# A change to a kernel

A Trainium2 kernel in Tile. Each change is traced through the code before it is run; then its result is given, and at the end why.

## The inputs

From the reference program:

~~~python
D_MODEL = 2048
BATCH = 1
SEQ = 512
DEPTH = 1
CHUNK = 64
Q_BLOCK = 128
HEAD_DIM = 64
N_HEADS_DIFF = D_MODEL // (4 * HEAD_DIM)
N_HEADS_SB = D_MODEL // (4 * HEAD_DIM)
N_HEADS_CH = D_MODEL // (4 * HEAD_DIM)
DIFF_WIDTH = N_HEADS_DIFF * 2 * HEAD_DIM
SB_WIDTH = N_HEADS_SB * HEAD_DIM
CH_WIDTH = N_HEADS_CH * HEAD_DIM
MIX_WIDTH = DIFF_WIDTH + SB_WIDTH + CH_WIDTH
QKV_WIDTH = 3 * MIX_WIDTH
LEFT_CHUNKS = 8
BAND = (LEFT_CHUNKS + 1) * CHUNK
MAX_REL = 128
N_REL = (CHUNK - 1) + MAX_REL + 1
D_FF = 5632
CONV_WIDTH = 3
NORM_EPS = 1e-6
SUBLN_EPS = 1e-5
kernel_name = 'hybrid_chunk_causal_diff_sb_band_encoder'
_drawn_inputs = setup_inputs
def setup_inputs(seed: int = 0) -> dict:
    key = jax.random.key(seed)
    ks = jax.random.split(key, 20)
    def nrm(k, shape, scale):
        return jax.random.normal(k, shape, jnp.float32) * scale
    def gain(k, shape):
        return 1.0 + nrm(k, shape, 0.05)
    return {
        'x': nrm(ks[0], (BATCH, SEQ, D_MODEL), 1.0),
        'attn_norm': gain(ks[1], (DEPTH, D_MODEL)),
        'w_qkv': nrm(ks[2], (DEPTH, D_MODEL, QKV_WIDTH), D_MODEL ** -0.5),
        'lambda_q1': nrm(ks[3], (DEPTH, HEAD_DIM), 0.1),
        'lambda_k1': nrm(ks[4], (DEPTH, HEAD_DIM), 0.1),
        'lambda_q2': nrm(ks[5], (DEPTH, HEAD_DIM), 0.1),
        'lambda_k2': nrm(ks[6], (DEPTH, HEAD_DIM), 0.1),
        'diff_subln': gain(ks[7], (DEPTH, 2 * HEAD_DIM)),
        'sb_norm': gain(ks[8], (DEPTH, N_HEADS_SB, HEAD_DIM)),
        'rel_bias': nrm(ks[9], (DEPTH, N_HEADS_CH, N_REL), 0.2),
        'ch_norm': gain(ks[10], (DEPTH, N_HEADS_CH, HEAD_DIM)),
        'w_o': nrm(ks[11], (DEPTH, MIX_WIDTH, D_MODEL), MIX_WIDTH ** -0.5),
        'ffn_norm': gain(ks[12], (DEPTH, D_MODEL)),
        'w_gate': nrm(ks[13], (DEPTH, D_MODEL, D_FF), D_MODEL ** -0.5),
        'w_up': nrm(ks[14], (DEPTH, D_MODEL, D_FF), D_MODEL ** -0.5),
        'conv_w': nrm(ks[15], (DEPTH, CONV_WIDTH, D_FF), CONV_WIDTH ** -0.5),
        'conv_b': nrm(ks[16], (DEPTH, D_FF), 0.02),
        'w_down': nrm(ks[17], (DEPTH, D_FF, D_MODEL), D_FF ** -0.5),
        'final_norm': gain(ks[18], (D_MODEL,)),
    }
def setup_inputs(seed=0):
    import zlib
    import numpy as np
    out = dict(_drawn_inputs(seed))
    spreads = {}
    factors = {'lambda_q1': 4.379,
     'lambda_k1': 3.175,
     'lambda_q2': 64.0,
     'sb_norm': 2.939,
     'ch_norm': 2.73,
     'conv_b': 6.856,
     'diff_subln': 4.242,
     'ffn_norm': 3.115}
    for name, (base, spread) in spreads.items():
        noise = np.random.default_rng([zlib.crc32(name.encode()), seed]).standard_normal(out[name].shape)
        drawn = base * np.exp(spread * noise) if base else spread * noise
        out[name] = jnp.asarray(drawn.astype(out[name].dtype))
    for name, factor in factors.items():
        out[name] = (out[name] * factor).astype(out[name].dtype)
    return out
~~~

## The kernel

This version passes the check below. Parts that the changes do not touch are left out, as marked.

~~~python
from contextlib import ExitStack
import concourse.bass as bass
import concourse.tile as tile
from concourse import mybir
from concourse.masks import make_identity
from concourse._compat import with_exitstack
F32 = mybir.dt.float32
F32R = mybir.dt.float32r
AF = mybir.ActivationFunctionType
ALU = mybir.AluOpType
PSUM = bass.MemoryType.PSUM
DRAM = bass.MemoryType.DRAM
P = 128
S = 512
D = 2048
KT = D // P
NB = S // P
HD = 64
NFT = 44
CH = 4
NCH = NFT // CH
NSEV = 32
NEG = -3.0e38
FAR = -(2.0**127)
SB_WAIT = 28
NORM_EPS = 1e-6
SUBLN_EPS = 1e-5
LAM_INIT = 0.2
WID = [512, 384, 256, 128]
OFF = [128, 640, 1024, 0]
TRI = 1280
PAD = 128
C_AN, C_FN, C_LN, C_CB, C_CW, C_SUB, C_SB, C_CH, C_END = 0, 16, 32, 48, 92, 224, 225, 229, 233
@with_exitstack
def trunk(ctx, tc, xT, wqkv, wo, wo15, wgu, wd, par, lam4, rel, out):
# ... lines 36 to 38 left out
    const = ctx.enter_context(tc.tile_pool(name="const", bufs=1))
    wraw = ctx.enter_context(tc.tile_pool(name="wraw", bufs=2))
    wspl = ctx.enter_context(tc.tile_pool(name="wspl", bufs=3))
    big = ctx.enter_context(tc.tile_pool(name="big", bufs=1))
    dram = ctx.enter_context(tc.tile_pool(name="dram", bufs=1, space=DRAM))
    ps_acc = ctx.enter_context(tc.tile_pool(name="ps_acc", bufs=4, space=PSUM))
    ps_att = ctx.enter_context(tc.tile_pool(name="ps_att", bufs=4, space=PSUM))
    def split(hi, lo, src):
        a = act.copy(out=hi, in_=src)
        d = dve.tensor_tensor(out=lo, in0=src, in1=hi.bitcast(F32), op=ALU.subtract)
        return a.ins, d.ins
    def mm3(o, l, r, start, stop, on=False):
        for i, (x, y) in enumerate(((0, 1), (1, 0), (0, 0))):
            pe.matmul(o, l[x], r[y], start=start and i == 0, stop=stop and i == 2, skip_group_check=on)
    def load_unit(src, to=None):
        raw = wraw.tile([P, 2048], F32, tag="raw", name="raw")
        sync.dma_start(raw, src)
        halves = []
        for h in range(2):
            if to is None:
                wh = wspl.tile([P, 1024], F32R, tag="wh", name="wh")
                wl = wspl.tile([P, 1024], F32R, tag="wl", name="wl")
# ... lines 61 to 65 left out
    def acc_bank(name="acc"):
        return ps_acc.tile([P, S], F32, tag="acc", name=name)
    def att_bank(name="att"):
        return ps_att.tile([P, S], F32, tag="att", name=name)
    def rsqrt(dst, ssq, n, eps, tmp, key, bufs=6, tag="t2"):
        w = ssq.shape[-1]
        v = tmp.tile([P, S], F32, tag=tag, name=f"v_{key}", bufs=bufs)[:, 0:w]
        dve.tensor_scalar(out=v, in0=ssq, scalar1=1.0 / n, scalar2=eps, op0=ALU.mult, op1=ALU.add)
        y = tmp.tile([P, S], F32, tag=tag, name=f"y_{key}", bufs=bufs)[:, 0:w]
        act.activation(y, v, AF.Ln)
        act.activation(y, y, AF.Exp, scale=-0.5)
        q = tmp.tile([P, S], F32, tag=tag, name=f"q_{key}", bufs=bufs)[:, 0:w]
        act.activation(q, y, AF.Square)
        dve.scalar_tensor_tensor(out=q, in0=q, scalar=-0.5, in1=v, op0=ALU.mult, op1=ALU.mult)
        dst = q if dst is None else dst
        dve.scalar_tensor_tensor(out=dst, in0=q, scalar=1.5, in1=y, op0=ALU.add, op1=ALU.mult)
        return dst
    pt = const.tile([P, C_END], F32, name="pt")
    act.dma_start(pt, par)
    act.preload_act_table_set("natural_log_exp_and_others")
    y_dram = dram.tile([P, KT, S], F32, name="y_dram")
    x_dram = dram.tile([P, KT, S], F32, name="x_dram")
    ab_dram = dram.tile([P, 2, NSEV, S // 2], F32, name="ab_dram")
    t_dram = dram.tile([P, 4, NSEV // 2, S // 2], F32, name="t_dram")
    a_dram = dram.tile([P, NFT - NSEV, S], F32, name="a_dram")
    s_dram = [dram.tile([P, 2048], F32, name=f"s_dram{i}") for i in range(4)]
    c_dram = [dram.tile([P, NB, D], F32, name=f"c_dram{i}") for i in range(NSEV // 16)]
    b_dram = dram.tile([P, KT // 2, 4, S // 2], F32, name="b_dram")
    def feature_tiles(tag, name, dtype=F32R):
        pairs = [big.tile([P, 2, S], dtype, tag=f"{tag}{j}", name=f"{name}{j}") for j in range(KT // 2)]
        return [t[:, i, :] for t in pairs for i in range(2)]
    hh, hl = feature_tiles("bh", "hh"), feature_tiles("bl", "hl")
    rs1 = const.tile([P, S], F32, tag="rs", name="rs1")
    rs1c = const.tile([P, NB], F32, name="rs1c")
    nlam = const.tile([P, 1], F32, name="nlam")
    subg = const.tile([P, 1], F32, name="subg")
    ident = const.tile([P, P], F32, name="ident")
    ones_r = const.tile([P, P], F32R, name="ones_r")
    ones = ones_r.bitcast(F32)
    pair1 = const.tile([P, P], F32R, name="pair1")
    def part(h, k):
        return h[0][k], h[1][k]
    h1 = (hh, hl)
    def project_T(halves, h, dst, ks=range(KT), first=0, last=KT - 1):
        for k in ks:
            wh, wl = halves[k // 8]
            c = (k % 8) * P
            mm3(dst, (wh[:, c : c + P], wl[:, c : c + P]), part(h, k), k == first, k == last)
    def start_up(tmp, places, load_next):
        units = [[], []]
        xs = []
        def load_w(u, h, piece=0, pieces=1):
            if h == piece == 0:
                raw[0] = wraw.tile([P, 2048], F32, tag="raw", name="raw")
            if piece == 0:
                wh = wspl.tile([P, 1024], F32R, tag="wh", name="wh")
                wl = wspl.tile([P, 1024], F32R, tag="wl", name="wl")
                units[u].append((wh, wl))
            wh, wl = units[u][h]
            n = 1024 // pieces
            src, dst = slice(h * 1024 + piece * n, h * 1024 + (piece + 1) * n), slice(piece * n, (piece + 1) * n)
            sync.dma_start(raw[0][:, src], wqkv[u, :, src])
            split(wh[:, dst], wl[:, dst], raw[0][:, src])
        def split_x(j, i):
            k = 2 * j + i
            gain = pt[:, C_AN + k : C_AN + k + 1]
            act.activation(hh[k], xs[j][:, i, :], AF.Copy, scale=gain)
            dve.scalar_tensor_tensor(
                out=hl[k], in0=xs[j][:, i, :], scalar=gain, in1=hh[k].bitcast(F32), op0=ALU.mult, op1=ALU.subtract
            )
        raw = [None]
        ssum = tmp.tile([P, S], F32, tag="t2", name="ssum")
        for j in range(KT // 2):
            pool_, tag = places[j]
            xs.append(pool_.tile([P, 2, S], F32, tag=tag, name="xin"))
# ... lines 141 to 160 left out
    def input_scale(tmp, ssum):
        ssq = att_bank("ssq1")
        pe.matmul(ssq, ones, ssum, start=True, stop=True)
        rsqrt(rs1, ssq, D, NORM_EPS, tmp, "n1")
    def input_scale_columns():
        tr = att_bank("tr1")
        for i in range(NB):
            pe.transpose(out=tr[:, i * P : (i + 1) * P], in_=rs1[:, i * P : (i + 1) * P], identity=ident)
        dve.tensor_copy(rs1c, tr.rearrange("p (i t) -> p i t", t=P)[:, :, 0])
    def constants(tmp, khigh):
# ... lines 171 to 177 left out
        dist = tmp.tile([P, S], F32, tag="bias", name="dist", bufs=2)
# ... lines 179 to 182 left out
        scr = tmp.tile([P, S], F32, tag="t2", name="scr")
# ... lines 184 to 195 left out
    with ExitStack() as actx:
        qk = actx.enter_context(tc.tile_pool(name="qk", bufs=2))
        vp = actx.enter_context(tc.tile_pool(name="vp", bufs=4))
        tmp = actx.enter_context(tc.tile_pool(name="tmp", bufs=6))
        f5 = actx.enter_context(tc.tile_pool(name="f5", bufs=4))
        r10 = actx.enter_context(tc.tile_pool(name="r10", bufs=2))
        sm = actx.enter_context(tc.tile_pool(name="sm", bufs=3))
        LO, HI = slice(0, HD), slice(HD, P)
        khp = actx.enter_context(tc.tile_pool(name="khp", bufs=1))
        khigh = [khp.tile([P, S], F32R, tag=f"kh{c}", name=f"kh{c}") for c in range(2)]
        def values_unit(m, s, banks, halves):
            for kk in range(8):
                k = 8 * s + kk
# ... lines 209 to 221 left out
        def values_out(m, banks):
            vs = []
            for g in range(2):
                if m < 4:
                    v = vp.tile([P, 2, NB, P], F32R, tag="v", name="v")
                    vs.append((v[:, 0], v[:, 1]))
                else:
                    v = vp.tile([P, NB, 5 * HD], F32R, tag="v", name="vv")
# ... lines 230 to 250 left out
        def project_head(n, nxt):
            u = HEADS_AT + 2 * n
            q_bank, k_bank = acc_bank("q"), acc_bank("k")
            for j, bank in enumerate((q_bank, k_bank)):
# ... lines 255 to 258 left out
                f = tmp.tile([P, S], F32, tag="t2", name="f")
                scale = HD**-0.5 if j == 0 else 1.0
                dve.scalar_tensor_tensor(out=f, in0=bank, scalar=scale, in1=rs1, op0=ALU.mult, op1=ALU.mult)
                a0 = qk.tile([P, S], F32R, tag=f"a0{j}", name=f"a0{j}")
                a1 = qk.tile([P, S], F32R, tag=f"a1{j}", name=f"a1{j}")
# ... lines 264 to 281 left out
        def parts():
            ts = [r10.tile([P, PAD + TRI], F32R, tag=t, name=t) for t in ("rh", "rl")]
            for t in ts:
                pool.memset(t[:, 0:PAD].bitcast(F32), 0.0)
            return [t[:, PAD:] for t in ts], [t for t in ts]
        def by_key(p, j):
            return (p[:, 0 : 2 * P], 2) if j == NB - 1 else (p[:, PAD + OFF[j] : PAD + OFF[j] + WID[j]], j)
        def block_scores(qkh, c, i, bank, strict=False):
            q, k, kh = qkh
            qt, kt = slice(i * P, (i + 1) * P), slice(0, max(i + 1, 2) * P)
            pe.matmul(bank[:, kt], q[c][:, qt], k[c][:, kt], start=True, stop=False)
            pe.matmul(bank[:, kt], q[c][:, qt], kh[c][:, kt], start=False, stop=not strict)
            if strict:
                w = P if i == 0 else 2 * P
                kt = slice((i + 1) * P - w, (i + 1) * P)
                pe.matmul(bank[:, kt], far[0], far[1][:, 2 * P - w :], start=False, stop=True)
        UOFF = [0, 128, 384, 768]
        def softmax_block(qkh, c, i, bias, dst, sums, n):
# ... lines 300 to 302 left out
            mx = sm.tile([P, 1], F32, tag="mx", name="mx")
# ... lines 304 to 315 left out
        def transposed(w):
            (ph, pl), p = parts()
            for j in reversed(range(NB)):
                bank = att_bank("tr")
                for i in range(j, NB):
                    o = UOFF[i] + j * P
                    pe.transpose(out=bank[:, (i - j) * P : (i - j + 1) * P], in_=w[:, o : o + P], identity=ident)
                t = slice(OFF[j], OFF[j] + WID[j])
                split(ph[:, t], pl[:, t], bank[:, 0 : WID[j]])
                yield 1
            return p
        def values_pair(c, v, p, c_tile, o):
            bank = att_bank("pv")
            first, second = (slice(3 * HD, 5 * HD), slice(2 * HD, 4 * HD)) if c == 0 else (slice(0, P), slice(HD, 3 * HD))
            for j in range(NB):
                (ph, i), (pl, _) = by_key(p[0], j), by_key(p[1], j)
                pe.matmul(bank[:, i * P : S], v[:, j, second], pl, start=j == 0, stop=False)
                pe.matmul(bank[:, i * P : S], v[:, j, first], ph, start=False, stop=j == NB - 1)
            rows, other = ((LO, HI), (HI, LO))[c]
            act.copy(out=c_tile[rows], in_=bank[other])
            dve.tensor_tensor(out=o[rows], in0=bank[rows], in1=c_tile[rows], op=ALU.add)
        def finish(o, summer, n, eps, gain, slot):
            sq = tmp.tile([P, S], F32, tag="t2", name="osq")
            act.activation(sq, o, AF.Square)
            sh = tmp.tile([P, S], F32R, tag="t2", name="osh")
            sl = tmp.tile([P, S], F32R, tag="t2", name="osl")
# ... lines 342 to 346 left out
            rs = rsqrt(None, bank, n, eps, tmp, "o")
            def last():
                split(y1[0][slot], y1[1][slot], o)
            dve.scalar_tensor_tensor(out=o, in0=o, scalar=gain, in1=rs, op0=ALU.mult, op1=ALU.mult)
# ... lines 351 to 362 left out
        def o_tile():
            return tmp.tile([P, S], F32, tag="t2", name="o")
        def diff_head(h, qkh, vs):
            bias = bias_diff
            dve.tensor_scalar(out=bias, in0=bias, scalar1=0.5, scalar2=None, op0=ALU.mult)
            w = f5.tile([P, TRI], F32, tag="f5", name="w")
            for i in reversed(range(NB)):
                n = (i + 1) * P
                pr = f5.tile([P, 2, S], F32, tag="f5", name="pr")
                sums = sm.tile([P, 2], F32, tag="sums", name="sums")
                for c in range(2):
                    softmax_block(qkh, c, i, bias, pr[:, c, 0:n], sums, c)
                r = sm.tile([P, 2], F32, tag="r", name="r")
# ... lines 376 to 400 left out
        def pair_out(vs, p0, p1, gain, slot):
            v = vs()
            o, ct = o_tile(), tmp.tile([P, S], F32, tag="t2", name="ct")
            values_pair(0, v, p0, ct, o)
            yield 2
            values_pair(1, v, p1, ct, o)
            yield 1
            yield from finish(o, pair1, HD, NORM_EPS, gain, slot)
        def chunk_pair(p, qkh, vs):
            ws = []
            for c in range(2):
                bias = tmp.tile([P, S], F32, tag="bias", name="rbias", bufs=2)
                pool.dma_start(bias, rel[2 * p + c])
                dve.memset(bias[0:HD, S - HD : S], NEG)
                w = f5.tile([P, TRI], F32, tag="f5", name="w")
                ws.append(w)
                for i in reversed(range(NB)):
                    n = (i + 1) * P
                    sums = sm.tile([P, 2], F32, tag="sums", name="sums")
                    t = w[:, UOFF[i] : UOFF[i] + n]
                    softmax_block(qkh, c, i, bias, t, sums, 0)
                    r = sm.tile([P, 2], F32, tag="r", name="r")
                    dve.reciprocal(r[:, 0:1], sums[:, 0:1])
                    dve.tensor_scalar(out=t, in0=t, scalar1=r[:, 0:1], scalar2=None, op0=ALU.mult)
                    yield 2
            yield 3
            p0 = yield from transposed(ws[0])
            yield 1
            p1 = yield from transposed(ws[1])
            yield 1
            yield from pair_out(vs, p0, p1, pt[:, C_CH + p : C_CH + p + 1], 12 + p)
        def stick_pair(p, qkh, vs):
            zs = []
            for c in range(2):
                z = f5.tile([P, TRI], F32, tag="f5", name="z")
                zs.append(z)
                for i in reversed(range(NB)):
                    w = (i + 1) * P
                    bank = att_bank("z")
                    block_scores(qkh, c, i, bank, True)
                    act.copy(out=z[:, UOFF[i] : UOFF[i] + w], in_=bank[:, 0:w])
                    yield 1
                l = f5.tile([P, TRI], F32, tag="f5", name="l")
# ... lines 444 to 454 left out
            yield 6
            p1 = yield from transposed(zs[1])
            yield 1
            yield from pair_out(vs, p0, p1, pt[:, C_SB + p : C_SB + p + 1], 8 + p)
        TOTAL = {diff_head: 30, stick_pair: 33 + SB_WAIT, chunk_pair: 39}
        NH, HEADS_AT = 16, 16
        ready, vtiles, pending, far = {}, {}, [], []
        def far_masks():
            t = tmp.tile([P, S], F32R, tag="bias", name="far", bufs=2)
            b = tmp.tile([P, S], F32, tag="t2", name="diagonal")
# ... lines 465 to 477 left out
        def unit_order():
            yield from (HEADS_AT, HEADS_AT + 1)
            for n in range(NH):
                if n + 1 < NH:
                    yield from (HEADS_AT + 2 * n + 2, HEADS_AT + 2 * n + 3)
                if n + 2 < NH:
                    yield n + 2
        def load_last():
            raw = wraw.tile([P, 4, P], F32, tag="raw", name="wlast")
            sync.dma_start(raw, wo15)
            wh = wspl.tile([P, 4, P], F32R, tag="wh", name="whl")
            wl = wspl.tile([P, 4, P], F32R, tag="wl", name="wll")
            split(wh, wl, raw)
            return wh, wl
        order = [wqkv[u] for u in unit_order()] + [wo[m] for m in range(KT)]
        order.insert(-12, None)
        ahead = []
        def load_next():
            if order:
                src = order.pop(0)
                ahead.append(load_last() if src is None else load_unit(src))
        def nxt():
            load_next()
            return ahead.pop(0)
        def head(n):
            f, i = ((diff_head, n), (stick_pair, n - 8), (chunk_pair, n - 12))[(n >= 8) + (n >= 12)]
            return f(i, ready.pop(n), lambda: vtiles[n // 2][n % 2]), TOTAL[f]
        def following(n):
            yield from project_head(n + 1, nxt)
            m, s = (n + 2) // 2, n % 2
            if s == 0:
                vbanks[:] = [acc_bank("v0"), acc_bank("v1")]
            yield from values_unit(m, s, vbanks, nxt())
            if s == 1:
                vtiles[m] = values_out(m, vbanks)
        def weave(n, others, count, lead=0, slack=0, last=True):
            att, total = head(n)
            done, emitted = 0, lead
            for _ in range(lead):
                next(others)
            for w in att:
                done += w
                while emitted < count and (emitted - lead) * (total + slack) < done * (count - lead):
                    emitted += 1
                    next(others, None)
            for _ in others if last else ():
                pass
        def load_y(k, n):
            yi = wraw.tile([P, 4, S], F32, tag="raw", name="yi")
            sync.dma_start(yi[:, 0:n, :], y_dram[:, k : k + n, :])
            for i in range(n):
                split(y1[0][k + i], y1[1][k + i], yi[:, i, :])
        def first_outputs():
            last = project_head(NH - 1, nxt)
            for _ in range(2 * KT):
                next(last)
                yield
            y1[:] = feature_tiles("bh", "yh"), feature_tiles("bl", "yl")
            load_y(0, 4)
            for _ in last:
                pass
            for u in range(4):
                halves = nxt()
                if u < 2:
                    wo_banks.extend([acc_bank("wo"), acc_bank("wo")])
                for k4 in range(8 * (u // 2), 8 * (u // 2) + 8, 4):
                    if u == 0:
                        load_y(k4 + 4, 4)
                    if u == 1 and k4 == 4:
                        load_y(12, 2)
                        pending.pop(0)()
                    for h in range(2):
                        for k in range(k4, min(k4 + 4, KT - 1)):
                            project_T([halves[h]] * 2, y1, wo_banks[u % 2 * 2 + h], (k,))
                            yield
        wo_banks = []
        vbanks = [acc_bank("v0"), acc_bank("v1")]
        v_first, ssum1 = start_up(tmp, [(f5, "f5")] * 4 + [(r10, "rh"), (r10, "rl")] * 2, load_next)
        for s in range(2):
            for _ in values_unit(0, s, vbanks, v_first[s]):
                pass
        first = project_head(0, nxt)
        for _ in range(KT):
            next(first)
        bias_diff = constants(tmp, khigh)
        input_scale(tmp, ssum1)
        for _ in first:
            pass
        input_scale_columns()
        vtiles[0] = values_out(0, vbanks)
        for n in range(NH - 2):
            if n == 7:
                far_masks()
            weave(n, following(n), 48, 8 if n == 0 else 0)
        last = first_outputs()
        weave(NH - 2, last, 46, last=False)
        weave(NH - 1, last, 46, 2, 14)
        pending.pop(0)()
        whl, wll = nxt()
        for m in range(4):
            mm3(wo_banks[m], (whl[:, m, :], wll[:, m, :]), part(y1, KT - 1), False, True)
    rs2 = const.tile([P, S], F32, tag="rs", name="rs2")
    h2p = ctx.enter_context(tc.tile_pool(name="h2p", bufs=1))
    ssum2 = h2p.tile([P, S], F32, tag="ssum", name="ssum2")
    h2 = []
    for n in "hl":
        pairs = [h2p.tile([P, 2, S], F32R, tag=f"h2{n}{j}", name=f"h2{n}{j}") for j in range(KT // 2)]
        h2.append([t[:, i, :] for t in pairs for i in range(2)])
    with ExitStack() as actx:
        st = actx.enter_context(tc.tile_pool(name="st2", bufs=3))
        def residual(m, bank):
            xr = st.tile([P, S], F32, tag="xr", name="xr")
# ... lines 590 to 592 left out
            xg = st.tile([P, S], F32, tag="t2", name="xg2")
            dve.tensor_scalar(
                out=xg, in0=xr, scalar1=pt[:, C_FN + m : C_FN + m + 1], scalar2=None, op0=ALU.mult
            )
            split(h2[0][m], h2[1][m], xg)
            sq = st.tile([P, S], F32, tag="t2", name="sq2")
            act.activation(sq, xr, AF.Square)
            if m == 0:
                pool.tensor_copy(ssum2, sq)
            else:
                pool.tensor_tensor(out=ssum2, in0=ssum2, in1=sq, op=ALU.add)
        for m in range(KT):
            if m < 4:
                bank = wo_banks[m]
# ... lines 607 to 610 left out
    with ExitStack() as actx:
        r4 = actx.enter_context(tc.tile_pool(name="r4", bufs=5))
        fp = actx.enter_context(tc.tile_pool(name="fp", bufs=2))
        gp = actx.enter_context(tc.tile_pool(name="gp", bufs=2))
        HS = S // 2
        def convolved(f, g):
            cv = fp.tile([P, S], F32, tag="cv", name="cv", bufs=1)
# ... lines 618 to 625 left out
            for t in (1, 0):
                dve.scalar_tensor_tensor(
# ... lines 628 to 630 left out
                    in1=cv,
                    op0=ALU.mult,
                    op1=ALU.add,
                )
            return cv, act.activation(cv, cv, AF.Silu).ins
        def new_g():
            g = gp.tile([P, 2 + 2 * S], F32, tag="g", name="g")
            pool.memset(g[:, 0:2], 0.0)
            return g, g[:, 2 + S : 2 + 2 * S]
        def store(f, u):
            if f < NSEV:
                pool.dma_start(ab_dram[:, :, f, :], u.rearrange("p (a b) -> p a b", b=HS))
            else:
                pool.dma_start(a_dram[:, f - NSEV, :], u)
        def tile_before(f):
            ts = [second[f % 2 * 2 + t][0].bitcast(F32)[:, 3, :] for t in range(2)]
            for t in range(2):
                sync.dma_start(ts[t], ab_dram[:, t, f - 4, :])
            return ts
        def token_sums(f, b11, b12, u, t12, t34):
            b21, b22 = u[:, 0:HS], u[:, HS:S]
            t1, t2, t3, t4 = t12[:, 0:HS], t12[:, HS:S], t34[:, 0:HS], t34[:, HS:S]
            dve.tensor_tensor(out=t1, in0=b11, in1=b12, op=ALU.subtract)
            dve.tensor_tensor(out=t3, in0=b22, in1=b12, op=ALU.subtract)
            for dst, x, y in ((t2, b22, t1), (t4, t2, b21)):
                dve.scalar_tensor_tensor(out=dst, in0=x, scalar=-1.0, in1=y, op0=ALU.mult, op1=ALU.subtract)
            for n, t in ((0, t12), (2, t34)):
                pool.dma_start(t_dram[:, n : n + 2, f // 8 * 4 + f % 4, :], t.rearrange("p (a b) -> p a b", b=HS))
        def plain(f):
            g, u = new_g()
            bg = acc_bank("g")
            project_T(load_unit(wgu[f, 0]), h2, bg)
            if f == 0:
                ssq = att_bank("ssq2")
                pe.matmul(ssq, ones, ssum2, start=True, stop=True)
                rsqrt(rs2, ssq, D, NORM_EPS, r4, "n2", 5, "r")
            dve.tensor_tensor(out=g[:, 2 : S + 2], in0=bg, in1=rs2, op=ALU.mult)
            cv, _ = convolved(f, g)
            bu = acc_bank("u")
            project_T(load_unit(wgu[f, 1]), h2, bu)
            dve.tensor_tensor(out=u, in0=bu, in1=rs2, op=ALU.mult)
            dve.tensor_tensor(out=u, in0=u, in1=cv, op=ALU.mult)
            store(f, u)
        def parts_of(pool_, tag, j, src, n):
            p = [pool_.tile([P, 4, HS], F32R, tag=f"{tag}{x}{j}", name=f"{tag}{x}{j}") for x in "hl"]
            split(p[0][:, 0:n, :], p[1][:, 0:n, :], src[:, 0:n, :])
            return p
        def sums(j):
            xt = r4.tile([P, 2, S], F32, tag="r", name="xt")
            b = r4.tile([P, 4, HS], F32, tag="r", name="b")
            t = r4.tile([P, 4, HS], F32, tag="r", name="t")
            sync.dma_start(xt, x_dram[:, j :: KT // 2, :])
            for dst, i, tok in ((0, 0, slice(HS, S)), (1, 0, slice(0, HS)), (slice(2, 4), 1, slice(0, S))):
                dst = b[:, dst, :] if i == 0 else b[:, dst, :].rearrange("p a b -> p (a b)")
                dve.scalar_tensor_tensor(
                    out=dst,
                    in0=xt[:, i, tok],
                    scalar=pt[:, C_FN + j + 8 * i : C_FN + j + 8 * i + 1],
                    in1=rs2[:, tok],
                    op0=ALU.mult,
                    op1=ALU.mult,
                )
            pool.dma_start(b_dram[:, j], b)
            dve.tensor_tensor(out=t[:, 0, :], in0=b[:, 1, :], in1=b[:, 0, :], op=ALU.subtract)
            dve.tensor_tensor(out=t[:, 2, :], in0=b[:, 3, :], in1=b[:, 0, :], op=ALU.subtract)
            for n, x, y in ((1, b[:, 3, :], t[:, 0, :]), (3, t[:, 1, :], b[:, 2, :])):
                dve.scalar_tensor_tensor(out=t[:, n, :], in0=x, scalar=-1.0, in1=y, op0=ALU.mult, op1=ALU.subtract)
            return parts_of(big, "b", j, t, 4)
        def blocks(j):
            b = r4.tile([P, 3, HS], F32, tag="r", name="b")
            sync.dma_start(b, b_dram[:, j, 1:4, :])
            return parts_of(h2p, "h2", j, b, 3)
        def strassen(f, first=False, last=False):
            half = slice(0, 1024), slice(1024, 2048)
            g, u = new_g()
            def block(name):
                return r4.tile([P, 1024], F32, tag="r", name=name)
            a21 = block("a21") if first else None
            a11 = block("a11")
            z = wraw.tile([P, 2, 1024], F32, tag="raw", name="z")
            sync.dma_start(z[:, 0, :], wgu[f, 1][:, half[1]])
            sync.dma_start(a11, wgu[f, 0][:, half[0]])
            sync.dma_start(z[:, 1, :], wgu[f, 0][:, half[0]])
            if first:
                sync.dma_start(a21, wgu[f, 1][:, half[0]])
            else:
                for i in range(2):
                    pool.dma_start(z[:, i, :], wgu[f, 1][:, half[0]], accum_op=ALU.add)
            def later():
                a12, a22 = block("a12"), block("a22")
                sync.dma_start(a12, wgu[f, 0][:, half[1]])
                behind.append(sync.dma_start(a22, wgu[f, 1][:, half[1]]).ins)
                return a12, a22
            def halves(src):
                wh = wspl.tile([P, 1024], F32R, tag="wh", name="wh")
                wl = wspl.tile([P, 1024], F32R, tag="wl", name="wl")
                last_split[:] = split(wh, wl, src)
                return wh, wl
            def add(dst, x):
                dve.tensor_tensor(out=dst, in0=dst, in1=x, op=ALU.add)
            bank1, bank2 = acc_bank("c1"), acc_bank("c2")
            lo, hi = slice(0, HS), slice(HS, S)
            before, behind = None, []
            U = fp.tile([P, HS], F32, tag="U", name="U", bufs=2)
            X = fp.tile([P, HS], F32, tag="X", name="X", bufs=1)
            def product(w, comb, n, dst, start, stop):
                for k in range(8):
                    c = slice(k * P, (k + 1) * P)
                    h = comb[k]
                    mm3(dst, (w[0][:, c], w[1][:, c]), (h[0][:, n, :], h[1][:, n, :]), start and k == 0, stop and k == 7, True)
            def p1(start):
                product(w1, second, 0, bank1[:, lo], start, not start)
            def p6(start):
                product(w6, sums_, 1, bank1[:, hi], start, not start)
            def p57():
                product(halves(z[:, 0, :]), sums_, 0, bank2[:, lo], True, False)
                product(halves(z[:, 1, :]), sums_, 2, bank2[:, hi], False, True)
            def snap1():
                act.copy(out=U, in_=bank1[:, lo])
                dve.tensor_tensor(out=U, in0=bank1[:, hi], in1=U, op=ALU.add)
            def snap2():
                dve.tensor_tensor(out=X, in0=bank2[:, lo], in1=U, op=ALU.add)
                dve.tensor_tensor(out=u[:, hi], in0=bank2[:, hi], in1=X, op=ALU.add)
            def p2():
                product(w2, second, 1, bank1[:, lo], False, True)
                act.copy(out=g[:, 2 : 2 + HS], in_=bank1[:, lo])
            def p3(bank, alone):
                product(halves(a12), second, 2, bank[:, lo], alone, alone)
            def p4():
                product(halves(a22), sums_, 3, bank2[:, hi], False, True)
            if last:
                a12, a22 = later()
                w1 = halves(a11)
                s2 = a11
                add(s2, z[:, 0, :])
                product(w1, second, 0, bank1[:, lo], True, True)
                act.copy(out=U, in_=bank1[:, lo])
                w2 = halves(a12)
                add(a12, s2)
                p2()
                bank3 = att_bank("c3")
                p3(bank3, True)
                product(halves(s2), sums_, 1, bank1[:, hi], False, True)
                dve.tensor_tensor(out=U, in0=bank1[:, hi], in1=U, op=ALU.add)
                product(halves(z[:, 1, :]), sums_, 2, bank2[:, hi], True, True)
                dve.tensor_tensor(out=X, in0=bank2[:, hi], in1=U, op=ALU.add)
                bank4, bank5 = att_bank("c4"), att_bank("c5")
                product(halves(z[:, 0, :]), sums_, 0, bank4[:, lo], True, True)
                dve.tensor_tensor(out=u[:, hi], in0=bank4[:, lo], in1=X, op=ALU.add)
                dve.tensor_tensor(out=U, in0=bank4[:, lo], in1=U, op=ALU.add)
                dve.tensor_tensor(out=g[:, 2 + HS : 2 + S], in0=bank3[:, lo], in1=U, op=ALU.add)
                product(halves(a22), sums_, 3, bank5[:, lo], True, True)
                dve.tensor_tensor(out=u[:, lo], in0=bank5[:, lo], in1=X, op=ALU.add)
            elif first:
                for i in range(2):
                    add(z[:, i, :], a21)
                p57()
                w1 = halves(a11)
                s2 = z[:, 0, :]
                add(s2, a11)
                w6 = halves(s2)
                second.extend(blocks(j) for j in range(KT // 2))
                a12, a22 = later()
                p6(True)
                p1(False)
                snap1()
                snap2()
            else:
                a12, a22 = later()
                w1 = halves(a11)
                s2 = a11
                add(s2, z[:, 0, :])
                w6 = halves(s2)
                p1(True)
                p6(False)
                snap1()
                p57()
                snap2()
            if f < NSEV and f % 8 >= 4:
                with tc.issue_after(behind[0]):
                    before = tile_before(f)
            if not last:
                w2 = halves(a12)
                add(a12, s2)
                p2()
                p3(bank2, False)
                p4()
                dve.tensor_tensor(
                    out=g[:, 2 + HS : 2 + HS + S].rearrange("p (a b) -> p a b", b=HS),
                    in0=bank2.rearrange("p (a b) -> p a b", b=HS),
                    in1=U.unsqueeze(1).to_broadcast([P, 2, HS]),
                    op=ALU.add,
                )
            cv, silu = convolved(f, g)
            dve.scalar_tensor_tensor(out=u, in0=u, scalar=-1.0, in1=cv, op0=ALU.mult, op1=ALU.mult)
            if last:
                return silu, u
            store(f, u)
            if before is not None:
                token_sums(f, *before, u, g[:, 2 : 2 + S], cv)
        NPLAIN = 4
        for f in range(NPLAIN):
            plain(f)
            if f == 0:
                sums_ = [sums(j) for j in range(KT // 2)]
        second, last_split = [], []
        for f in range(NPLAIN, NFT - 1):
            strassen(f, f == NPLAIN)
        silu, u_last = strassen(NFT - 1, last=True)
    with ExitStack() as actx:
        rw = actx.enter_context(tc.tile_pool(name="rw", bufs=2))
        fe = actx.enter_context(tc.tile_pool(name="fe", bufs=2))
        ep = actx.enter_context(tc.tile_pool(name="ep", bufs=1))
        HS = S // 2
        with tc.issue_after(silu):
            act.preload_act_table_set("natural_log_exp_and_others")
        def pair(n, dtype=F32R, name="w"):
            pool_, tag, j = (big, "b", n) if n < 8 else (h2p, "h2", n - 8)
            return [pool_.tile([P, 1024], dtype, tag=f"{tag}{x}{j}", name=f"{name}{x}") for x in "hl"]
        def gated(c, n):
            raw = wraw.tile([P, CH, S], F32, tag="raw", name="araw")
            sync.dma_start(raw, a_dram[:, c * CH - NSEV : (c + 1) * CH - NSEV, :])
            ah, al = [], []
            for i in range(CH // 2):
                h, l = [t.rearrange("p (a b) -> p a b", b=S) for t in pair(n + i, name="a")]
                split(h, l, raw[:, 2 * i : 2 * i + 2, :])
                ah += [h[:, n, :] for n in range(2)]
                al += [l[:, n, :] for n in range(2)]
            return ah, al
        def down(units, a, add, t=slice(0, S), between=None):
            w = t.stop - t.start
            for g, halves in enumerate(units):
                for mm in range(4):
                    m = g * 4 + mm
                    bank = att_bank("dn")[:, 0:w]
                    for i in range(CH):
                        wh, wl = halves[mm // 2]
                        o = (mm % 2) * S + i * P
                        mm3(
                            bank,
                            (wh[:, o : o + P], wl[:, o : o + P]),
                            (a[0][i][:, t], a[1][i][:, t]),
                            i == 0,
                            i == CH - 1,
                        )
                    add(m, t, bank)
                if between is not None:
                    next(between, None)
        ORDER = [(n, b) for b in range(2) for n in (1, 5, 7, 6)] + [(n, b) for b in range(2) for n in (2, 3, 4)]
        early = [t for b in range(2) for t in pair(8 + b, F32, "f")]
        def features(c, i):
            n, b = ORDER[i]
            src = early.pop(0) if early else fe.tile([P, 1024], F32, tag="f", name="f")
            if n <= 3:
                k = (c + 2 * b + int(n > 1)) * CH
                pool.dma_start(src, ab_dram[:, int(n == 3), k : k + CH, :].rearrange("p a b -> p (a b)"))
            else:
                k = (c // 2 + b) * CH
                t = {5: 0, 6: 1, 7: 2, 4: 3}[n]
                pool.dma_start(src, t_dram[:, t, k : k + CH, :].rearrange("p a b -> p (a b)"))
            return src
        def feature_parts(i, src):
            p = pair(10 + i if i < 6 else i - 6, name="f")
            split(*p, src)
            return p
        raws = [0]
        def weights(src):
            raws[0] += 1
            raw = (rw, wraw)[raws[0] % 2].tile([P, 2048], F32, tag="raw", name="raw")
            sync.dma_start(raw, src)
            return [raw.rearrange("p (m i c) -> p m i c", m=4, i=4)[:, :, 2 * h : 2 * h + 2, :] for h in range(2)]
        def add(dst, x, y):
            dve.tensor_tensor(out=dst, in0=x, in1=y, op=ALU.add)
        class Seven:
            def __init__(self, c, g, fs):
                self.c, self.g, self.fs = c, g, fs
                self.banks, self.s2 = {}, {}
                self.formed = c == g == 0
            def load(self):
                c, g = self.c, self.g
                w = {}
                for b in range(2):
                    w["11", b] = weights(wd[c + 2 * b, g])
                    if self.formed:
                        w["22", b], w["21", b] = [weights(s_dram[2 * b + s]) for s in range(2)]
                    else:
                        w["21", b], w["22", b] = [weights(wd[c + 2 * b + i, g + 1]) for i in range(2)]
                for b in range(2):
                    w["12", b], w["x22", b] = [weights(wd[c + 2 * b + 1, g + j]) for j in range(2)]
                self.w = w
            def prepare(self, k):
# ... lines 922 to 926 left out
                if n in (1, 2, 4):
                    self.src = a[{1: "11", 2: "12", 4: "x22"}[n]]
                elif n == 6:
                    self.src = self.s2[b][h]
                else:
                    s2 = self.s2[b][h] if n == 3 else None
                    dst, x, y = {
                        5: (a["22"], a["21"], a["22"]),
                        7: (a["21"], a["21"], a["11"]),
                        3: (s2, s2, a["12"]),
                    }[n]
                    if n == 3 or not self.formed:
                        add(dst, x, y)
                    self.src = dst
            def prepare_6(self, k):
                n, b = ORDER[k // 2]
                h, w = k % 2, self.w
                if n == 7:
                    if h == 0:
                        self.s2[b] = [t.rearrange("p (m i c) -> p m i c", m=4, i=2) for t in pair(8 + b, F32, "s")]
                    add(self.s2[b][h], w["22", b][h], w["11", b][h])
            def parts(self, between):
                src = self.src
                wh = wspl.tile([P, 1024], F32R, tag="wh", name="wh")
                wl = wspl.tile([P, 1024], F32R, tag="wl", name="wl")
                hv, lv = [w.rearrange("p (i m c) -> p m i c", i=2, m=4) for w in (wh, wl)]
                act.copy(out=hv, in_=src)
                between()
                dve.tensor_tensor(out=lv, in0=src, in1=hv.bitcast(F32), op=ALU.subtract)
                self.ws = wh, wl
            def multiply(self, k):
                n, b = ORDER[k // 2]
                h = k % 2
                r = {1: "1", 2: "1", 5: "5", 3: "5", 7: "7", 4: "7", 6: "6"}[n]
                if r not in self.banks:
                    new = acc_bank if r in "16" else att_bank
                    self.banks[r] = [new(f"r{r}") for _ in range(2)]
                f = self.fs[n, b]
                for i in range(2):
                    o, w = (2 * h + i) * HS, slice(i * S, (i + 1) * S)
                    for t in range(2):
                        q = slice(o + t * P, o + (t + 1) * P)
                        mm3(
                            self.banks[r][t],
                            (f[0][:, q], f[1][:, q]),
                            (self.ws[0][:, w], self.ws[1][:, w]),
                            n in (1, 5, 6, 7) and b == h == i == 0,
                            b == h == i == 1,
                            True,
                        )
            def put(self, e, row, t):
                col = slice((self.g + row) * S, (self.g + row + 1) * S)
                pool.dma_start(c_dram[self.c // 4][:, 2 * t : 2 * t + 2, col], e)
            def out_tile(self):
                return ep.tile([P, 2, S], F32, tag="e", name="c")
            def sums(self, k):
                r = self.banks
                if k == 12:
                    self.U = ep.tile([P, 2, S], F32, tag="u", name="U")
                    for t in range(2):
                        act.copy(out=self.U[:, t, :], in_=r["1"][t])
                elif k == 17:
                    self.e = self.out_tile()
                    for t in range(2):
                        add(self.U[:, t, :], r["6"][t], self.U[:, t, :])
                        add(self.e[:, t, :], r["5"][t], self.U[:, t, :])
                elif k == 18:
                    for t in range(2):
                        add(self.e[:, t, :], r["7"][t], self.e[:, t, :])
                    self.put(self.e, 1, 1)
                elif k == 26:
                    e = self.out_tile()
                    for t in range(2):
                        act.copy(out=e[:, t, :], in_=r["1"][t])
                    self.put(e, 0, 0)
                elif k == 28:
                    e = self.out_tile()
                    for t in range(2):
                        add(e[:, t, :], r["5"][t], self.U[:, t, :])
                    self.put(e, 0, 1)
                elif k == 30:
                    for t in range(2):
                        add(self.U[:, t, :], r["7"][t], self.U[:, t, :])
                    self.put(self.U, 1, 0)
        c0 = NSEV // CH
        NSTEP = 2 * len(ORDER)
        fs = [{} for _ in range(0, c0, 4)]
        units = [Seven(c, g, fs[c // 4]) for c in range(0, c0, 4) for g in (0, 2)]
        FIRST = dict(enumerate((0, 1, 2, 4, 6, 8, 9, 12, 14, 16, 19, 20, 22), 1))
        NEXT = dict(enumerate((8, 9, 13, 20, 22, 24, 26, 36, 37, 40, 44, 48, 50, 52)))
# ... lines 1017 to 1021 left out
        def load_features():
            if wanted:
                n, i = wanted.pop(0)
                loaded.append(features(4 * n, i))
        def split_features(n, i):
            fs[n][ORDER[i]] = feature_parts(i, loaded.pop(0))
        x2 = []
        def load_residual(n):
            for t in pair(10 + n, F32, "x"):
                t = t.rearrange("p (a b) -> p a b", b=S)
                pool.dma_start(t, x_dram[:, len(x2) : len(x2) + 2, :])
                x2.extend(t[:, n, :] for n in range(2))
        for _ in range(4):
            load_features()
        with tc.issue_after(last_split[0]), tc.issue_after(last_split[1]):
            split_features(0, 0)
        E = mybir.EngineType
        with tc.manual_schedule(engines={E.PE, E.DVE, E.Activation, E.SP, E.Pool}):
# ... lines 1040 to 1043 left out
            for s in range(len(units) * NSTEP + 3):
# ... lines 1045 to 1055 left out
                if s in at:
                    split_features(*at[s])
                    if at[s] > (0, 3):
                        load_features()
                if u == len(units) - 1 and k in (18, 21, 24, 26):
                    load_residual((18, 21, 24, 26).index(k))
        def plus(m, t, bank):
            dve.tensor_tensor(out=x2[m][:, t], in0=bank, in1=x2[m][:, t], op=ALU.add)
        def turned():
            yield
            for g in range(4):
                cs = []
                for c in c_dram:
                    cs.append(rw.tile([P, NB, S], F32, tag="raw", name="cs"))
# ... lines 1070 to 1081 left out
        ssum3 = h2p.tile([P, S], F32, tag="ssum", name="ssum3")
        def squares(m, t, bank):
            plus(m, t, bank)
            sq = rw.tile([P, S], F32, tag="raw", name="sq3")
            act.activation(sq[:, t], x2[m][:, t], AF.Square)
            if m == 0:
                pool.tensor_copy(ssum3[:, t], sq[:, t])
            else:
                e = pool if m < 14 else dve
                e.tensor_tensor(out=ssum3[:, t], in0=ssum3[:, t], in1=sq[:, t], op=ALU.add)
        class Temporaries:
            places = [(ep, "u"), (ep, "e"), (fe, "f")]
            def tile(self, shape, dtype, tag, name, bufs):
                pool_, tag = self.places[0]
                self.places.append(self.places.pop(0))
                return pool_.tile([P, 1024], dtype, tag=tag, name=name)[:, 0:S]
        def last_norm(t, queues):
            w = t.stop - t.start
            ssq = att_bank("ssq3")[:, 0:w]
            pe.matmul(ssq, ones, ssum3[:, t], start=True, stop=True)
            rsqrt(rs3[:, t], ssq, D, NORM_EPS, Temporaries(), "n3")
            yield
            for m in range(KT):
                dve.scalar_tensor_tensor(
                    out=x2[m][:, t],
                    in0=x2[m][:, t],
                    scalar=pt[:, C_LN + m : C_LN + m + 1],
                    in1=rs3[:, t],
                    op0=ALU.mult,
                    op1=ALU.mult,
                )
                queues[m % len(queues)].dma_start(out[:, m, t], x2[m][:, t])
# ... lines 1114 to 1121 left out
        rs3 = const.tile([P, S], F32, tag="rs", name="rs3")
        t0, t1 = slice(0, S // 2), slice(S // 2, S)
        kept = [pair(n, name="k") for n in range(8)]
        kept = [kept[2 * g : 2 * g + 2] for g in range(4)]
# ... lines 1126 to 1129 left out
def _layout(i):
    import numpy as np
    def unit(w):
        return w.reshape(KT, P, P).transpose(1, 0, 2).reshape(P, 2048)
    w = np.asarray(i["w_qkv"])[0]
    units, heads = [], []
# ... lines 1136 to 1143 left out
    wqkv = np.stack(units)
    wo = np.asarray(i["w_o"])[0].reshape(KT, P, KT, P).transpose(2, 1, 0, 3).reshape(KT, P, 2048)
    wo15 = wo[0:4, :, 15 * P :].transpose(1, 0, 2).copy()
    wo[0:4] = wo[0:4].reshape(2, 2, P, 2, 1024).transpose(3, 0, 2, 1, 4).reshape(4, P, 2048)
    gu = np.stack([np.asarray(i["w_gate"])[0], np.asarray(i["w_up"])[0]])
    wgu = gu.reshape(2, KT, P, NFT, P).transpose(3, 0, 2, 1, 4).reshape(NFT, 2, P, 2048)
    wd = np.asarray(i["w_down"])[0].reshape(NCH, CH, P, 4, 4, P).transpose(0, 3, 2, 4, 1, 5).reshape(NCH, 4, P, 2048)
    col = lambda a: np.asarray(a).reshape(-1, P).T
# ... lines 1152 to 1168 left out
    rel = np.stack([rel[:, P - 1 - p : P - 1 - p + S] for p in range(P)], axis=1)
    xT = np.asarray(i["x"])[0].T.reshape(KT, P, S).transpose(1, 0, 2)
    return {"xT": xT, "wqkv": wqkv, "wo": wo, "wo15": wo15, "wgu": wgu, "wd": wd, "par": par, "lam4": lam4, "rel": rel}
def kernel(**inputs):
# ... lines 1173 to 1179 left out
    for name, a in _layout(inputs).items():
        a = np.ascontiguousarray(a)
        arrays[f"in_{name}"] = a
        args.append(nc.dram_tensor(f"in_{name}", a.shape, _mybir.dt.from_np(a.dtype), kind="ExternalInput").ap())
    args.append(nc.dram_tensor("out_0", (P, KT, S), F32, kind="ExternalOutput").ap())
# ... lines 1185 to 1189 left out
~~~

## The check

Each version is built for the chip and then run in the instruction-level simulator with its race detector on. The run must end, and the outputs must be finite and agree with the reference within bounds. A version can fail by a data race, a semaphore race, a deadlock, NaN or inf, wrong values, a read of memory that it has not written, or a refusal by the build. The simulator fills memory that was never written with NaN and refuses most reads of bytes that still belong to an earlier tile. Tile gives a tile its slot at its first write; tiles of one tag take their slots in the order in which the code first writes them, while other ready work may be reordered; a deadlock over slots is found when the kernel is built.

## Change 1, to the kernel above

~~~diff
--- before.py
+++ after.py
@@ -828,7 +828,7 @@
             store(f, u)
             if before is not None:
                 token_sums(f, *before, u, g[:, 2 : 2 + S], cv)
-        NPLAIN = 4
+        NPLAIN = 5
         for f in range(NPLAIN):
             plain(f)
             if f == 0:
~~~

### Trace

1. One hunk: `NPLAIN = 4` becomes `NPLAIN = 5`. The plain loop now covers f = 0..4 and the strassen loop f = 5..42, with `first` at f = 5 and `last` still at f = 43. Touched: weight traffic for f = 4 (tags "raw", "wh", "wl"), the `h2` tiles, `second`, tags "g", "cv" and "r", the banks of `acc_bank`, and the DRAM tiles `ab_dram` and `t_dram`.

2. Loops by hand. Before: plain 0..3, strassen first = 4, then 5..42, last 43. After: plain 0..4, strassen first = 5, then 6..42, last 43. The call `strassen(f, f == NPLAIN)` follows the constant, so exactly one call has `first`. `sums_` is still built at f = 0, after `rs2` is written there.

3. Does plain(4) have its operands? It runs `project_T(load_unit(wgu[f, 0]), h2, bg)`. The `h2` tiles hold tags "h2h0".."h2l7" and are replaced by `blocks(j)` through `parts_of(h2p, "h2", j, b, 3)`. Those are first written inside the first strassen call, now f = 5, after plain(4) in code order. The reuse waits for the releases of `h2`, and plain(4) does not depend on any later tile. This closes with `second.extend(blocks(j) for j in range(KT // 2))` standing only in the `first` branch.

4. Does any slot order change in the first strassen? Tag "r" has 5 slots: `a21`, `a11`, then eight short-lived "b" tiles, then `a12`, `a22`. The sequence is that of f = 4 before, preceded by one more plain body, which takes no "r" tile except at f = 0. Tag "g" has two slots and alternates by allocation, not by the parity of f. No new cycle arises from the printed lines.

5. `tile_before(5)` under `first`: the guard `f < NSEV and f % 8 >= 4` gives 5 % 8 = 5, so it is true. It uses `second[2]` and `second[3]`, block 3, which `parts_of(..., 3)` does not fill; the DMA fills it from `ab_dram[:, t, 1, :]`, written by plain(1). `second` has eight entries by then. Its order behind `behind[0]` holds, since `later()` was called in that branch. Closed.

6. Is the value of plain(4) the right one for `ab_dram`? `store(4, u)` takes the branch f < 32 and writes `ab_dram[:, :, 4, :]`, with u = up times the activated gate. Strassen would have stored the same kind of quantity after its sign fix. So `ab_dram` is fully covered for f = 0..31.

7. What else did strassen(4) write? At its end: `if before is not None: token_sums(f, *before, u, ...)`. For f = 4 the guard 4 % 8 = 4 held, so `before` was set and `token_sums(4, ...)` stored `t_dram[:, n : n + 2, f // 8 * 4 + f % 4, :]`, that is index 0 of dimension 2, for n = 0 and n = 2. `plain` ends at `store(f, u)` and has no such call. Does another f reach index 0? The index is 4*(f//8) + f%4 for f % 8 in 4..7: f = 5, 6, 7 give 1, 2, 3; f = 12 gives 4; f = 31 gives 15. Index 0 belongs to f = 4 alone, and `token_sums` is the only printed writer of `t_dram`.

8. Is index 0 read? `features(c, i)` for n in (5, 7, 6, 4) reads `t_dram[:, t, k : k + CH, :]` with k = (c // 2 + b) * CH. For c = 0, b = 0, k = 0, so indices 0..3 are loaded. `ORDER[1]` is (5, 0), so the second of the four early `load_features()` calls plausibly reaches it; the list `wanted` is left out, but `multiply` needs `self.fs[5, 0]` for the first unit. Block 0 of all four t planes has 256 columns per partition that nothing wrote.

9. Consequence: the DMA reads never-written DRAM bytes, NaN in the simulator, as the source of the feature tiles. Scheduling cannot supply the missing write. The writers of `s_dram` are in lines left out and do not matter here.

10. Forecast: slots, `second` and `ab_dram` hold. The certain fault on every schedule is the read of `t_dram` index 0, whose only writer went away with strassen(4). It is met first as a read of unwritten memory; NaN in the output would be its later sign.

Verdict before the run: it reads memory that it has not written, or goes out of bounds (chance of passing: 2 in 100).

### Result

The version produced NaN or inf.

~~~text
NonfiniteError: t_dram_83 has 32768 nan elements, 25%
~~~

## Trying a fix

Steps 7 and 8 found it. One load of `t_dram`, `features(0, i)`, takes 128 × 4 × 256 = 131072 elements; index 0 holds 32768, the message's 25%. `plain(4)` must call `token_sums` itself, with tile 0 reloaded into tag "r", because `second` does not exist yet.

~~~diff
--- before.py
+++ after.py
@@ -672,4 +672,8 @@
             dve.tensor_tensor(out=u, in0=u, in1=cv, op=ALU.mult)
             store(f, u)
+            if f % 8 >= 4:
+                b = r4.tile([P, 2, HS], F32, tag="r", name="before")
+                sync.dma_start(b, ab_dram[:, :, f - 4, :])
+                token_sums(f, b[:, 0, :], b[:, 1, :], u, g[:, 2 : 2 + S], cv)
         def parts_of(pool_, tag, j, src, n):
             p = [pool_.tile([P, 4, HS], F32R, tag=f"{tag}{x}{j}", name=f"{tag}{x}{j}") for x in "hl"]
~~~

`token_sums(4, ...)` fills index 0 of all four planes from the stored tile 0 and the finished `u`. `g[:, 2 : 2 + S]` and `cv` have had their last reads by then, as in `strassen`. Tag "r" takes one more short-lived tile of half its slot size, so no space is added. The remaining risk is a slot order around the first Strassen call, or a left-out line tied to the old constant; both look small. Chance of passing: 88 in 100.

The patched version passed the check.

The patched version passed, so the load and the `token_sums` call in `plain` supply the missing data; it was not run on a chip. This cures the fault and keeps all of the change, with a reload of tile 0 that `tile_before(4)` made before the change. "`plain(4)` must call `token_sums` itself" is too strong: the loop `for f in range(NPLAIN)` could call it after `plain(f)`, with tile 4 reloaded as well. That place is untested.

## Why change 1 failed

The rule comes from the code: moving a trip from `strassen` to `plain` drops every write that `strassen` makes for that f and `plain` does not, and in the printed code `t_dram` gets its data through `token_sums` alone. Before the change `strassen(4)` made that call, because f = 4 meets `if f < NSEV and f % 8 >= 4:`, while f = 0..3, the plain trips, do not.

By the code, a chip run (not run) would be harmed: the copy would fetch leftover DRAM bytes and multiply them into the output.

The trace in hindsight. Steps 7 and 8 decided it, and both hold. Step 10, and with it the verdict, names the wrong class of failure in "met first as a read of unwritten memory": the run reported a NonfiniteError, though from that same missing write. Step 4 puts `a21` before `a11`, which is the order of the tile calls; by first write in the code, `sync.dma_start(a11, wgu[f, 0][:, half[0]])` comes before the load of `a21`. The order is the same in both versions, so the step's conclusion stands. Step 8 leaned on the left-out list `wanted` for which load comes first. The result settles that unwritten data is really read, and the pass of the patched version shows no second fault behind it.

To carry over. When a constant moves loop trips from one routine to another, list every buffer the old routine wrote, including under guards on the index, and check that each later read of those indices still has a writer.
